# A change to a kernel

A Trainium2 kernel in raw Bass. Each change is traced through the code before it is run; then its result is given, and at the end why.

## The inputs

From the reference program:

~~~python
D_MODEL = 1024
BATCH = 1
SEQ = 512
DEPTH = 1
N_META = 16
D_MIX = D_MODEL
GLA_HEADS = 4
GLA_DK = D_MIX // 4 // GLA_HEADS
GLA_DV = D_MIX // 2 // GLA_HEADS
GLA_RANK = 16
GLA_TAU = 16.0
GLA_CHUNK = 64
GLA_PAD = GLA_CHUNK - N_META
SWA_HEADS = 8
SWA_KV_HEADS = 2
SWA_GROUP = SWA_HEADS // SWA_KV_HEADS
SWA_HD = D_MIX // 2 // SWA_HEADS
SWA_WINDOW = 128
SWA_BLOCK = 128
ROPE_DIM = SWA_HD // 4
ROPE_THETA = 500000.0
D_FF = 4 * D_MODEL
EPS = 1e-5
IN_SIZES = (GLA_HEADS * GLA_DK,
            GLA_HEADS * GLA_DK,
            GLA_HEADS * GLA_DV,
            GLA_HEADS * GLA_DV,
            GLA_RANK,
            SWA_HEADS * SWA_HD,
            SWA_KV_HEADS * SWA_HD,
            SWA_KV_HEADS * SWA_HD)
D_IN = sum(IN_SIZES)
CHUNK = 64
Q_BLOCK = 128
EPS_2 = 1e-6
DA_HEADS = 8
DA_HEAD_DIM = 64
DA_WIDTH = DA_HEADS * 2 * DA_HEAD_DIM
ROPE_THETA_2 = 10000.0
ML_HEADS = 4
ML_WIDTH = D_MODEL
ML_HEAD_DIM = ML_WIDTH // ML_HEADS
CONV_WIDTH = 4
D_FF_2 = 2816
def setup_inputs(seed=0):
    out = dict(first_inputs(seed))
    for name, value in second_inputs(seed + 1).items():
        if name != "x":
            out[name + "_2"] = value
    return out
def setup_inputs(seed=0):
    import zlib
    import numpy as np
    out = dict(_drawn_inputs(seed))
    spreads = {}
    factors = {'norm_mix_w': 2.874,
     'gla_norm_w': 5.855,
     'sinks': 64.0,
     'norm_ff_w': 3.049,
     'lambda_q1_2': 23.524,
     'lambda_k1_2': 64.0,
     'lambda_q2_2': 4.304,
     'lambda_k2_2': 2.802,
     'g_subln_2': 4.623,
     'conv_b_2': 8.0,
     'ml_skip_2': 8.0,
     'g_mlnorm_2': 7.05,
     'g_ff2_2': 3.032}
    for name, (base, spread) in spreads.items():
        noise = np.random.default_rng([zlib.crc32(name.encode()), seed]).standard_normal(out[name].shape)
        drawn = base * np.exp(spread * noise) if base else spread * noise
        out[name] = __import__('jax').numpy.asarray(drawn.astype(out[name].dtype))
    for name, factor in factors.items():
        out[name] = (out[name] * factor).astype(out[name].dtype)
    return out
~~~

## The kernel

This version passes the check below. Parts that the changes do not touch are left out, as marked.

~~~python
from contextlib import ExitStack
import numpy as np
import concourse.bass as bass
from concourse import mybir
F32 = mybir.dt.float32
F32R = mybir.dt.float32r
I32 = mybir.dt.int32
ALU = mybir.AluOpType
ACT = mybir.ActivationFunctionType
AX = mybir.AxisListType
P = 128
T = 512
META = 16
D = 1024
KT = D // P
NB = T // P
# ... lines 17 to 30 left out
STAGES, SPLITS, AHEAD = 3, 4, 3
# ... lines 32 to 43 left out
C_FF1 = C_OUT1 + KT
G_FF1 = DFF1 // (2 * P)
# ... lines 46 to 94 left out
def build(nc, t, out):
    ctx = ExitStack()
    with ctx:
# ... lines 98 to 101 left out
        bank = [ctx.enter_context(nc.psum_tensor(f"bank{b}", [P, T], F32)) for b in range(8)]
# ... lines 103 to 105 left out
        H = sb("H", [P, KT, T])
        xhi = sb("xhi", [P, KT, T], F32R)
        xlo = sb("xlo", [P, KT, T], F32R)
        mhi = sb("mhi", [P, KT, META], F32R)
        mlo = sb("mlo", [P, KT, META], F32R)
        hidhi = sb("hidhi", [P, 2, T], F32R)
# ... lines 112 to 131 left out
        def pc(name, k=0):
            return par[:, pcol[name] + k:pcol[name] + k + 1]
# ... lines 134 to 139 left out
        eps = sb("eps", [P, 2])
# ... lines 141 to 147 left out
        x_ready = sem("x_ready")
        hid_f32, hid_rounded, hid_ready = sem("hid_f32"), sem("hid_rounded"), sem("hid_ready")
        act_fn = sem("act_fn")
        acc_done, H_added = sem("acc_done"), sem("H_added")
        S = {}
        def s(name):
            if name not in S:
                S[name] = sem(name)
            return S[name]
# ... lines 157 to 165 left out
        def source(c):
# ... lines 167 to 171 left out
            if c < C_FF1:
                w, n0 = t["w_out"][0], (c - C_OUT1) * P
                half = D // 2
# ... lines 175 to 191 left out
        norm_g = {0: "norm_mix_w", 1: "norm_ff_w"}
        norm_eps = [EPS1] * 3 + [EPS2] * 4
        split_no = [0, 2, None, 3, 4, 10, None]
        split_last = [C_OUT1 - 1, C_FF1 - 1, C_FFA - 3, C_IN2 - 3, C_QKV - 1, C_QKV + 3, C_PA - 1, C_PB - 1,
                      C_OUT2 - 1, C_FFB - 1, CHUNKS - 3]
        H_base = {}
        n = 0
        for name, k in (("OUT1", KT), ("FF1", 8 * G_FF1), ("FFA", 8 * G_FF2), ("OUT2", KT), ("FFB", 8 * G_FF2)):
            H_base[name] = n
            n += k
        norm_H = [None, H_base["FF1"] - 8, H_base["FFA"] - 8, None, H_base["OUT2"] - 8, H_base["FFB"] - 8, n - 8]
        SUMMED = {1: 0, 2: 1, 4: 2, 5: 3}
# ... lines 204 to 210 stand in the diff
        PAR_T, META_T, PAR_OUT = KT + 1, KT + 6, 6
        def turned_at(kt):
            return PAR_T + kt + 1 + (kt >= 4)
        ss5, std5, rstd5 = (small[:, 232 + 5 * k:237 + 5 * k] for k in range(3))
        sqg, sqg_sum, std2 = [tl(26), tl(27)], tl(28), tl(31)
        sq = [tl(36), tl(37)]
        std, rstd = tl(38), tl(39)
        sq_sum = rstd
        u0 = [tl(27 + k) for k in range(4)]
        act_t = [tl(32), tl(33)]
        hid_t = [tl(34), tl(35)]
# ... lines 222 to 253 left out
        PT = tl(5, 6).rearrange("p (u q) -> p u q", u=6)
# ... lines 255 to 266 left out
        A, B, E = tiles(0, 8), tiles(8, 8), tiles(32, 8)
# ... lines 268 to 279 left out
        after = sb("after", [P, P])
# ... lines 281 to 310 left out
        def _(sp):
# ... lines 312 to 314 left out
            def load(c):
# ... lines 316 to 318 left out
                for src, at in parts:
# ... lines 320 to 322 left out
                    sp.dma_start(dst, src).then_inc(landed[c % STAGES], 16)
            def load_ffn(c0, i, static, steps):
                for j, src in enumerate(steps):
# ... lines 326 to 330 left out
                    sp.dma_start(dst, src).then_inc(landed[(static + j) % STAGES], 16)
# ... lines 332 to 342 left out
            load_ffn(C_FF1, 0, C_FF1, steps1(0))
            with sp.Fori(0, (G_FF1 - 1) // 3) as i:
                for m in range(3):
                    load_ffn(i * 12 + (C_FF1 + 4 + 4 * m), i, C_FF1 + 4 + 4 * m, steps1(i * 3 + (1 + m)))
# ... lines 347 to 356 left out
        def transfers(c):
            if C_OUT1 <= c < C_FF1:
# ... lines 359 to 365 left out
        extra = {st: sum(16 * (transfers(cc) - 1) for cc in range(C_FF1) if cc % STAGES == st) for st in range(STAGES)}
        def wait_landed(eng, c, static):
            st = static % STAGES
            if isinstance(c, int):
                eng.wait_ge(landed[st], landed_value(c))
            else:
                i, per, base = c
                eng.wait_ge(landed[st], i * (16 * per // STAGES) + ((base // STAGES + 1) * 16 + extra[st]))
        @block.scalar
        def _(act):
            link = Link(act, s("act_link"))
            A_ = nc.scalar.activation
            def hi(c, static=None):
                static = c if static is None else static
                if isinstance(c, int):
                    if c >= CHUNKS:
                        return
                    if c >= SPLITS:
                        act.wait_ge(chunk_done, c - SPLITS + 1)
                else:
                    i, per, base = c
                    act.wait_ge(chunk_done, i * per + (base - SPLITS + 1))
# ... lines 388 to 398 stand in the diff
            def square(k, kt):
                act.wait_ge(H_added, norm_H[k] + kt + 1)
                dst = sq[kt % 2]
                if k in SUMMED:
                    if kt == 0:
                        dst = sq_sum
                    elif kt >= 3:
                        act.wait_ge(s("sq_summed"), 5 * SUMMED[k] + kt - 2)
                elif kt >= 2:
                    act.wait_ge(s("sq_used"), kt - 1)
                A_(dst, H[:, kt, :], ACT.Square).then_inc(s("sq_ready"), 1)
            def square_gained(kt):
                if kt >= 3:
                    act.wait_ge(s("sqg_summed"), kt - 2)
                A_(sqg[kt % 2] if kt else sqg_sum, H[:, kt, :], ACT.Square, scale=pc("final_norm_w", kt)).then_inc(s("sqg_ready"), 1)
            def norm(k, first=0):
                for kt in range(first, KT):
                    square(k, kt)
                    if k == 2:
                        square_gained(kt)
                e = eps[:, 0:1] if norm_eps[k] == EPS1 else eps[:, 1:2]
                A_(small[:, 255:256], e, ACT.Sqrt)
                act.wait_ge(s("sq_used"), sq_used_end[k])
                if k == 2:
                    act.wait_ge(s("var23"), 1)
                    A_(std, std, ACT.Sqrt).then_inc(s("std_ready"), 1)
                    A_(std2, bank[7][:, :], ACT.Sqrt, scale=1.0 / D, bias=e).then_inc(s("std_ready"), 1)
                    k = 3
                else:
                    A_(std, bank[7][:, :], ACT.Sqrt, scale=1.0 / D, bias=e).then_inc(s("std_ready"), 1)
                for kt in range(KT):
                    act.wait_ge(s("u_ready"), 8 * split_seq[k] + kt + 1)
                    m = {3: 0, 4: 3, 5: 6}.get(k)
                    split_hi(split_no[k], kt, u0[kt % 4], 0.0 if m is None else mods[:, 8 * m + kt:8 * m + kt + 1])
            act.wait_ge(s("consts"), 1)
            A_(small[:, 255:256], eps[:, 0:1], ACT.Sqrt)
            for b in range(NB):
                act.wait_ge(s(f"x_loaded{b}"), 16)
                A_(xnorm[b], xrow[b], ACT.Square, accum_out=ss5[:, b:b + 1])
            act.wait_ge(s("meta_loaded"), 16)
            link(A_(mnorm, mrow, ACT.Square, accum_out=ss5[0:META, NB:NB + 1]))
            A_(std5, ss5, ACT.Sqrt, scale=1.0 / D, bias=eps[:, 0:1]).then_inc(s("std_ready"), 1)
            hi(0)
            for kt in range(5, KT):
                act.wait_ge(s("xt_done"), kt + 1)
                A_(H[:, kt, :], bank[kt % 4][:, :], ACT.Copy).then_inc(s("start_copied"), 1)
            act.wait_ge(s("xt_out"), PAR_OUT)
            for kt in range(KT):
                act.wait_ge(s("xt_done"), turned_at(kt))
                A_(xhi[:, kt, :], bank[4 + kt % 4][:, :], ACT.Copy, scale=pc("norm_mix_w", kt)).then_inc(s("x_rounded"), 1)
# ... lines 449 to 451 left out
            A_(mhi[:, :, :], um[:, :, :], ACT.Copy).then_inc(s("start_copied"), 1)
# ... lines 453 to 455 left out
            def level_decay(lv):
                act.wait_ge(s("diff_ready"), lv + 1)
                d = DE[lv % 2]
                A_(d, d, ACT.Exp, scale=1 / 16.0).then_inc(s("decay_ready"), 1)
            nmeta = 0
            for c, (name, c0) in enumerate(IN1):
# ... lines 462 to 498 left out
                if name == "sq" and j == 2:
                    act.wait_ge(s("sv_t"), 1)
                    A_(sv, bank[5][:, :].rearrange("p (b v) -> p b v", b=NB), ACT.Copy).then_inc(s("sv_out"), 1)
                if name == "gr" and j == 1:
                    level_decay(0)
                if name == "gr" and j == 0:
                    act.wait_ge(s("rot_zero"), 1)
                    act.wait_ge(s("in1_out"), c + 1)
                    for hb in (0, 64):
                        for x, y in ((0, 8), (8, 0)):
                            act.dma_start(rot[hb + x:hb + x + 8, :, :], sqk[hb + y:hb + y + 8, :, :]).then_inc(s("rot_in"), 16)
                            act.dma_start(skmrot[hb + x:hb + x + 8, :], skm[hb + y:hb + y + 8, :]).then_inc(s("rot_in"), 16)
                if c == 7:
# ... lines 512 to 518 left out
                    A_(e1m, e1m, ACT.Ln, bias=1.0).then_inc(s("softplus"), 1)
            def place(n):
# ... lines 521 to 523 left out
                for k0 in range(0, P, 2 * w):
                    for par_ in range(2):
                        for cp in range(2):
                            src = bank[4 * (n % 2) + 2 * par_ + cp][:, :].rearrange("p (c h i) -> p c h i", c=2, h=2)
# ... lines 528 to 539 left out
            A_(decay, gg[:, :, META + P - 1::P], ACT.Exp, scale=1 / 16.0).then_inc(s("kdecay_ready"), 1)
            act.wait_ge(s("kt_done"), 1)
            act.wait_ge(s("kd_made"), 1)
            for q in range(2):
                A_(kdT[:, 2 * q:2 * q + 2, :], bank[q][:, :].rearrange("p (c k) -> p c k", c=2), ACT.Copy)
            A_(kdmT, bank[2][0:META, 0:256], ACT.Copy)
            A_(svm, bank[2][0:META, 256:384], ACT.Copy)
            A_(vm, bank[3][0:META, :], ACT.Copy).then_inc(s("kt_out"), 1)
            A_(small[:, 255:256], eps[:, 0:1], ACT.Sqrt)
            for c in range(NB):
                act.wait_ge(s("o_done"), c + 1)
                for h in range(GH):
                    link(A_(tl(35)[:, 0:P], bank[c][:, h * P:(h + 1) * P], ACT.Square,
                            accum_out=ssg[:, c * GH + h:c * GH + h + 1]))
            A_(tl(35)[:, 0:1], ssg[:, 0:1], ACT.Copy).then_inc(s("oss"), 1)
            act.wait_ge(s("ovar"), 1)
            A_(rsg, ssg, ACT.Sqrt).then_inc(s("ostd"), 1)
            def sw_exp(b):
# ... lines 558 to 561 left out
                for u in range(SH):
                    link(A_(SW[m][:, u, k0:], SW[m][:, u, k0:], ACT.Exp, bias=nm[m][:, u:u + 1], accum_out=rs[m][:, u:u + 1]))
                A_(rs[m], rs[m], ACT.Copy).then_inc(s("sw_exp"), 1)
            sw_exp(0)
            sw_exp(1)
            for b in range(NB):
                if b:
                    act.wait_ge(s("sw_o"), b)
                for n, (g, kb) in enumerate(turns(b)):
                    act.wait_ge(s("sw_pt"), turned[b] + n + 1)
                    src, dst = bank[4 + (turned[b] + n) % 2], PT[:, 3 * g + kb, :]
                    if kb < 2:
                        ins = A_(dst, src[:, :], ACT.Copy)
                    else:
                        ins = A_(dst[0:META, :], src[0:META, :], ACT.Copy)
                    ins.then_inc(s("sw_pto"), 1)
                if b + 2 < NB:
                    sw_exp(b + 2)
            act.wait_ge(s("gla_mix"), NB)
            act.wait_ge(s("sw_mix"), NB)
            for kt in range(KT):
                split_hi(1, kt, mixo[:, kt, :])
            for c in range(C_OUT1, C_FF1):
# ... lines 585 to 598 stand in the diff
            def ffn2_group(g, base, hid0, chunk, last=False):
                hi(*chunk(0))
                for j in range(2):
                    act.wait_ge(chunk_done, 6 * g + (base + 2 * j + 1))
                    A_(act_t[j], bank[2 * j][:, :], ACT.Silu).then_inc(act_fn, 1)
                    hi(*chunk(1 + 2 * j))
                    act.wait_ge(hid_f32, 2 * g + (hid0 + j + 1))
                    A_(hidhi[:, j, :], hid_t[j], ACT.Copy).then_inc(hid_rounded, 1)
# ... lines 607 to 614 stand in the diff
                    ffn1_group(i * 3 + (1 + m), lambda j: ((i, 12, b0 + j), b0 + j))
            for g in range(G_FF1 - 3, G_FF1):
                ffn1_group(g, lambda j: (C_FF1 + 4 * g + j + AHEAD,), last=(g == G_FF1 - 1))
            norm(2)
            hi(C_FFA - 1 + AHEAD)
            ffn2_group(0, C_FFA, HID0["FFA"], lambda j: (C_FFA + j + AHEAD,))
# ... lines 621 to 624 left out
            for g in range(G_FF2 - 2, G_FF2):
                ffn2_group(g, C_FFA, HID0["FFA"], lambda j: (C_FFA + 6 * g + j + AHEAD,), last=(g == G_FF2 - 1))
            norm(4)
            hi(C_IN2 - 1 + AHEAD)
            act.wait_ge(s("rope_done"), 1)
            for i, name in enumerate(("c_cos2", "c_sin2")):
# ... lines 631 to 633 left out
            def rot_dma(bt):
                src = (A, B)[bt // 2][:, 4 * (bt % 2):4 * (bt % 2) + 4, :]
# ... lines 636 to 638 left out
                for r in (0, 64):
                    for a, b in ((0, 32), (32, 0)):
                        act.dma_start(rot2[bt][r + a:r + a + 32, :, :], src[r + b:r + b + 32, :, :])\
                            .then_inc(s(f"rot2_in{bt % 2}"), 16)
            for n, (name, c0) in enumerate(IN2):
# ... lines 644 to 651 left out
                if name == "q":
                    ins = A_(A[:, j, :], b, ACT.Copy, scale=AHD ** -0.5)
                elif name == "k":
                    ins = A_(B[:, j, :], b, ACT.Copy)
                else:
                    for x in range(2):
                        ins = A_(C[:, 2 * x:2 * x + 2, (j - 1) * P:(j + 1) * P],
                                 bank[(n - 1 + x) % 4][:, :].rearrange("p (b v) -> p b v", b=2), ACT.Copy)
# ... lines 660 to 663 left out
            def store_side(n, b):
# ... lines 665 to 668 left out
                A_(outst[n % 2], b, ACT.Copy).then_inc(s("side_out"), 1)
# ... lines 670 to 676 left out
            def group_out(g):
                b, hh = divmod(g, 2)
                act.wait_ge(s("oat_done"), g + 1)
                A_(A[:, 4 * hh:4 * hh + 4, b * P:(b + 1) * P], bank[7][:, :].rearrange("p (h q) -> p h q", h=4), ACT.Copy,
                   scale=sc[:, 63:64]).then_inc(s("ya_out"), 1)
            UNITS = NB * AH
            for i in range(UNITS + 1):
# ... lines 684 to 695 left out
                if i < UNITS:
# ... lines 697 to 701 left out
                    A_(amT[i % 2][:, 0:b + 1, :], bank[4][:, 0:N].rearrange("p (b q) -> p b q", q=P), ACT.Copy).then_inc(s("amt_out"), 1)
# ... lines 703 to 711 left out
            for m in range(3):
# ... lines 713 to 716 left out
                for pair in range(2):
                    c = C_QKV + 2 * m + pair
                    hi(c + AHEAD)
                    for q in range(4):
# ... lines 721 to 724 left out
                        A_((Ct, B, Dt)[m][:, 4 * pair + q, :], bank[q][:, :], ACT.Copy).then_inc(s("qkv_out"), 1)
# ... lines 726 to 733 left out
            A_(g8, g8, ACT.Identity, bias=b_if[:, 0:1]).then_inc(s("g8_ready"), 1)
# ... lines 735 to 739 left out
            A_(l4, l4, ACT.Ln, bias=1.0).then_inc(s("f_softplus"), 1)
            act.wait_ge(x_ready, 8 * 8)
            for i in range(8):
# ... lines 743 to 747 left out
                A_(heads, bank[i % 4][:, :].rearrange("p (h v) -> p h v", h=2), ACT.Copy).then_inc(s("vt_out"), 1)
            def pa_evac(n):
# ... lines 750 to 753 left out
                A_(pa_st, bank[pa_bank[n]][:, :], ACT.Copy).then_inc(s("pa_out"), 1)
# ... lines 755 to 759 left out
            def weights(h):
                for J in range(NB):
# ... lines 762 to 766 left out
                    A_(Wb[i % 2][:, 0:N], bank[i % 2][:, 0:N], ACT.Exp, bias=cT[:, 4 * J + h:4 * J + h + 1]).then_inc(s("wb_ready"), 1)
# ... lines 768 to 770 left out
            for h in range(MH):
# ... lines 772 to 777 left out
                A_(ssm[:, 4:5], ssm[:, 0:1], ACT.Copy).then_inc(s("mss"), 1)
# ... lines 779 to 819 left out
            A_(yss[:, 0:4], yss[:, 0:4], ACT.Sqrt, scale=1.0 / D, bias=eps[:, 1:2]).then_inc(s("ystd"), 1)
        @block.tensor
        def _(pe):
# ... lines 823 to 831 left out
            def project(c, out, static=None, filling=None):
                static = c if static is None else static
                wait_split(c)
                for kt in range(KT):
                    if filling is not None:
                        pe.wait_ge(x_ready, 8 * filling + kt + 1)
                    ins = three(out, *w(static, kt), xhi[:, kt, :], xlo[:, kt, :], kt == 0, kt == KT - 1)
                return ins
            def project_two(c, outs, filling, lag):
                wait_split(c)
                for step in range(KT + lag):
                    for n, kt in ((0, step), (1, step - lag)):
                        if not 0 <= kt < KT:
                            continue
                        if n == 0:
                            pe.wait_ge(x_ready, 8 * filling + kt + 1)
# ... lines 848 to 860 left out
            def norm(k, free):
                for semaphore, value in free:
                    pe.wait_ge(semaphore, value)
                if k in SUMMED:
                    pe.wait_ge(s("sq_summed"), 5 * SUMMED[k] + 5)
                    mm(bank[7][:, :], ones[:, :], sq_sum, start=True, stop=False).then_inc(s("sq_used"), 1)
                    if k == 2:
                        pe.wait_ge(s("sqg_summed"), 5)
                        mm(bank[6][:, :], ones[:, :], sqg_sum, start=True, stop=False).then_inc(s("sqg_used"), 1)
                    for m in range(2):
                        pe.wait_ge(s("sq_ready"), 8 * IDX[k] + 7 + m)
                        mm(bank[7][:, :], ones[:, :], sq[m], start=False, stop=(m == 1)).then_inc(s("sq_used"), 1)
                        if k == 2:
                            pe.wait_ge(s("sqg_ready"), 7 + m)
                            mm(bank[6][:, :], ones[:, :], sqg[m], start=False, stop=(m == 1)).then_inc(s("sqg_used"), 1)
# ... lines 876 to 899 left out
            def project_turning(c, out):
                wait_split(c)
                for kt in range(KT):
                    pe.wait_ge(x_ready, kt + 1)
# ... lines 904 to 995 left out
            def sw_scores(b):
                for n, h in enumerate(HEADS):
# ... lines 998 to 1007 left out
            for b in range(NB):
# ... lines 1009 to 1011 left out
                for n, (g, kb) in enumerate(turns(b)):
# ... lines 1013 to 1022 left out
                if b >= 2:
                    pe.wait_ge(s("sw_mix"), b - 1)
# ... lines 1025 to 1027 left out
                             else svm[:, 64 * g:64 * g + 64])
                        pt = PT[:, 3 * g + kb, :] if kb < 2 else PT[0:META, 3 * g + kb, :]
                        ins = mm(bank[6 + b % 2][64 * g:64 * g + 64, :], v, pt, start=(kb == (0 if b else 1)), stop=(kb == 2))
                ins.then_inc(s("sw_o"), 1)
            for c in range(C_OUT1, C_FF1):
                n = c - C_OUT1
# ... lines 1034 to 1040 stand in the diff
                    project_two(c0, [bank[0][:, :], bank[1][:, :]], filling, 2 if n1 == 2 else 0)
                for j in range(2 if first else 0, n1):
                    if not first:
                        pe.wait_ge(H_added, g * 8 + (hb - 8 + 4 + j + 1))
                    project(c0 + j, bank[j][:, :], static=st + j).then_inc(chunk_done, 1)
                def down(j, x):
                    ins = three(bank[(4 + x) % 8][:, :], *w(st + n1 + j, x), hidhi[:, j, :], hidlo[:, j, :], j == 0, j == 1)
                    if x == KT - 1:
                        ins.then_inc(chunk_done, 1)
                    elif j == 1:
                        ins.then_inc(acc_done, 1)
                if before_down is not None:
                    before_down()
                for j in range(2):
                    pe.wait_ge(hid_ready, g * 2 + (hid0 + j + 1))
                    wait_split(c0 + n1 + j)
# ... lines 1057 to 1069 stand in the diff
            def ada(m0, m1, out):
                pe.wait_ge(s("ada_acc"), m1)
                for q in range(8 * m0, 8 * m1):
                    ins = mm(out[:, q:q + 1], acc_ada[:, q * P:(q + 1) * P], ones[:, 0:1], start=True, stop=True)
                ins.then_inc(s("ada_done"), 1)
            pe.wait_ge(H_added, H_base["FFA"] - 4)
            ada(0, 1, bank[4])
            norm(2, [])
            ada(1, 3, bank[4])
            ada(3, 5, bank[5])
            ffn_group(0, C_FFA, 6, H_base["FFA"], HID0["FFA"], True, 3, C_FFA,
                      before_down=lambda: pe.wait_ge(s("mods_out"), 2))
            with pe.Fori(0, (G_FF2 - 1) // 2) as i:
                for m in range(2):
                    ffn_group(i * 2 + (1 + m), C_FFA, 6, H_base["FFA"], HID0["FFA"], False, None, C_FFA + 6 + 6 * m)
            norm(4, [(H_added, H_base["OUT2"] - 4)])
            ada(5, 9, bank[6])
            for n, (name, _) in enumerate(IN2):
# ... lines 1088 to 1160 left out
            for k in range(6):
# ... lines 1162 to 1164 left out
                for q in range(4):
# ... lines 1166 to 1168 left out
                    for kt in range(2):
                        if k % 4 == 0 or m == 0 or m == 2:
                            pe.wait_ge(x_ready, 8 * (5 if m < 2 else 6) + 2 * head + kt + 1)
# ... lines 1172 to 1184 left out
            def pa_chunk(n):
                project(C_PA + n, bank[pa_bank[n]][:, :], filling=7 if n == 0 else None).then_inc(chunk_done, 1)
# ... lines 1187 to 1199 left out
            def pb_part(n, part):
                wait_split(C_PB + n)
                for kt in part:
                    if n == 0:
                        pe.wait_ge(x_ready, 8 * 8 + kt + 1)
# ... lines 1205 to 1261 left out
            for n in range(KT):
                pe.wait_ge(s("merged"), KT) if n == 0 else None
                if n >= 4:
                    pe.wait_ge(H_added, H_base["OUT2"] + n - 3)
                project(C_OUT2 + n, bank[n % 4][:, :], filling=9 if n == 0 else None).then_inc(chunk_done, 1)
            norm(5, [])
            ffn_group(0, C_FFB, 6, H_base["FFB"], HID0["FFB"], True, 10, C_FFB)
            with pe.Fori(0, (G_FF2 - 1) // 2) as i:
                for m in range(2):
                    ffn_group(i * 2 + (1 + m), C_FFB, 6, H_base["FFB"], HID0["FFB"], False, None, C_FFB + 6 + 6 * m)
            for i in range(2 * NB):
                half, b = divmod(i, NB)
                if b == 0:
                    pe.wait_ge(H_added, H_base["FFB"] + 8 * (G_FF2 - 1) + 4 * (half + 1))
                for q in range(4):
                    ins = nc.tensor.transpose(bank[ybank(i)][:, q * P:(q + 1) * P], H[:, 4 * half + q, b * P:(b + 1) * P], ident[:, :])
                ins.then_inc(s("y_t"), 1)
        @block.vector
        def _(dve):
            V = nc.vector
            link = Link(dve, s("dve_link"))
            def lo(c, static=None):
                static = c if static is None else static
                if isinstance(c, int):
                    if c >= CHUNKS:
                        return
                    dve.wait_ge(chunk_hi, c + 1)
                else:
                    i, per, base = c
# ... lines 1291 to 1299 stand in the diff
                                                 op0=ALU.add, op1=ALU.subtract)
                ins.then_inc(x_ready, 1)
            def variance23():
                dve.wait_ge(s("sq_used"), sq_used_end[2])
                link(V.tensor_scalar(std, bank[7][:, :], EPS2 / D, EPS1 * EPS2, ALU.mult, ALU.add))
                dve.wait_ge(s("sqg_used"), 3)
                V.scalar_tensor_tensor(out=std, in0=bank[6][:, :], scalar=inv_d, in1=std, op0=ALU.mult, op1=ALU.add)\
                    .then_inc(s("var23"), 1)
            def rstd_of(k):
                dve.wait_ge(s("std_ready"), std_at[k])
                link(V.reciprocal(rstd, std))
            def norm(k, before_use=None):
                rstd_of(k)
                if before_use is not None:
                    before_use()
                gain = {3: lambda kt: gain23[:, kt:kt + 1], 4: lambda kt: gscale[:, 8 + kt:9 + kt],
                        5: lambda kt: gscale[:, 16 + kt:17 + kt]}.get(k) or (lambda kt: pc(norm_g[k], kt))
                seq = split_seq[k]
                m = {3: 0, 4: 3, 5: 6}.get(k)
                for kt in range(KT + 1):
                    if kt < KT:
                        if kt >= 4:
                            dve.wait_ge(x_ready, 8 * split_no[k] + kt - 3)
                        V.scalar_tensor_tensor(out=u0[kt % 4], in0=H[:, kt, :], scalar=gain(kt), in1=rstd,
                                               op0=ALU.mult, op1=ALU.mult).then_inc(s("u_ready"), 1)
                    if kt:
                        dve.wait_ge(s("u_ready"), 8 * seq + kt)
                        split_lo(split_no[k], kt - 1, u0[(kt - 1) % 4],
                                 None if m is None else mods[:, 8 * m + kt - 1:8 * m + kt])
            V.memset(ones[:, :], 1.0)
            V.memset(eps[:, 0:1], EPS1)
            V.memset(eps[:, 1:2], EPS2)
            V.memset(inv_d, 1.0 / D)
# ... lines 1333 to 1335 left out
            for kt in range(5):
                dve.wait_ge(s("xt_done"), kt + 1)
                V.tensor_copy(H[:, kt, :], bank[kt % 4][:, :]).then_inc(s("xt_out"), 1)
            dve.wait_ge(s("xt_done"), PAR_T)
            V.tensor_copy(par[:, :], bank[7][:, 0:196]).then_inc(s("xt_out"), 1)
            dve.wait_ge(s("std_ready"), std_at[0])
            link(V.reciprocal(rstd5, std5))
# ... lines 1343 to 1346 left out
            for kt in range(KT):
                dve.wait_ge(s("x_rounded"), kt + 1)
                V.scalar_tensor_tensor(out=xlo[:, kt, :], in0=bank[4 + kt % 4][:, :], scalar=pc("norm_mix_w", kt),
                                       in1=xhi[:, kt, :].bitcast(F32), op0=ALU.mult, op1=ALU.subtract).then_inc(x_ready, 1)
# ... lines 1351 to 1357 left out
            V.tensor_tensor(mlo[:, :, :], um[:, :, :], mhi[:, :, :].bitcast(F32), ALU.subtract).then_inc(s("xm_ready"), 1)
# ... lines 1359 to 1380 left out
            def diff(lv):
# ... lines 1382 to 1384 left out
                first, second = halves(bx, n)
# ... lines 1386 to 1388 left out
                V.tensor_tensor(d2, second, r, ALU.subtract).then_inc(s("diff_ready"), 1)
            def scale(lv):
# ... lines 1391 to 1422 left out
            def select(n):
# ... lines 1424 to 1427 left out
                for par_ in range(2):
                    for cp in range(2):
                        src = bank[4 * (n % 2) + 2 * par_ + cp][:, :].rearrange("p (c h i) -> p c h i", c=2, h=2)
                        link(V.copy_predicated(AT[:, 2 * cp:2 * cp + 2, par_::2, :], m, src))
                V.tensor_copy(sc[:, 58:59], sc[:, 1:2]).then_inc(s("selected"), 1)
            for lv in range(len(LEVELS)):
                if lv + 1 < len(LEVELS):
                    diff(lv + 1)
                else:
                    last = bx.rearrange("p j (c t) -> p j c t", c=NB)
                    V.tensor_tensor(DE[1].rearrange("p j (c t) -> p j c t", c=NB),
                                    last[:, :, :, P - 1:P].to_broadcast([P, 2, NB, P]), last, ALU.subtract)
                    V.tensor_tensor(e1m, gg[:, :, META - 1:META].to_broadcast([P, 2, META]), gg[:, :, 0:META],
                                    ALU.subtract).then_inc(s("kdiff_ready"), 1)
# ... lines 1442 to 1453 left out
            for n in range(NB):
                for j in range(2):
                    for hh in range(2):
                        r, c0 = slice(64 * hh, 64 * hh + 64), 128 * hh
                        src = bank[4 + n][r, j * 256 + c0:j * 256 + c0 + P]
# ... lines 1459 to 1474 left out
            for c in range(NB):
# ... lines 1476 to 1478 left out
                V.scalar_tensor_tensor(out=mixo[:, 0:4, c * P:(c + 1) * P], in0=bank[4 + c % 2][:, :].rearrange("p (h i) -> p h i", h=GH),
                                       scalar=pc("gla_norm_w"), in1=gr[:, :, c * P:(c + 1) * P],
# ... lines 1481 to 1484 left out
            def sw_mask(b):
# ... lines 1486 to 1488 left out
                for n, h in enumerate(HEADS):
# ... lines 1490 to 1495 left out
            def sw_mix(b):
                dve.wait_ge(s("sw_o"), b + 1)
                V.tensor_copy(mixo[:, 4:8, b * P:(b + 1) * P], bank[6 + b % 2][:, :].rearrange("p (i q) -> p i q", i=4)).then_inc(s("sw_mix"), 1)
            sw_mask(0)
            sw_mask(1)
            for b in range(NB):
# ... lines 1502 to 1504 left out
                link(V.reciprocal(rd, rd))
# ... lines 1506 to 1509 left out
                if b:
                    sw_mix(b - 1)
            sw_mix(NB - 1)
# ... lines 1513 to 1518 left out
            for kt in range(KT):
                split_lo(1, kt, mixo[:, kt, :])
            for c in range(C_OUT1, C_FF1):
                lo(c + AHEAD)
                n = c - C_OUT1
                dve.wait_ge(chunk_done, c + 1)
# ... lines 1525 to 1547 stand in the diff
                    else:
                        dve.wait_ge(chunk_done, g * per + (base + 2 * j + 2))
                        V.tensor_tensor(hid_t[j], bank[2 * j + 1][:, :], act_t[j], ALU.mult).then_inc(hid_f32, 1)
                    if per == 4:
                        dve.wait_ge(hid_f32, g * 2 + (hid0 + j + 1))
                    else:
                        lo(*chunk(1 + 2 * j))
# ... lines 1555 to 1574 stand in the diff
                a = pcol["b_ada_2"]
                link(V.tensor_tensor(mods[:, 8 * m0:8 * m1], src[:, 8 * m0:8 * m1], par[:, a + 8 * m0:a + 8 * m1], ALU.add))
                for n, name in names:
                    m = 3 * n + 1
                    link(V.scalar_tensor_tensor(out=gscale[:, 8 * n:8 * n + 8], in0=mods[:, 8 * m:8 * m + 8], scalar=one_col,
                                                in1=par[:, pcol[name]:pcol[name] + 8], op0=ALU.add, op1=ALU.mult))
# ... lines 1581 to 1586 left out
            norm(3, before_use=gains)
            lo(C_FFA - 1 + AHEAD)
            dve.wait_ge(s("std_ready"), std_at[2])
            link(V.reciprocal(rstd, std2))
            for kt in range(KT):
                ins = V.scalar_tensor_tensor(out=H[:, kt, :], in0=H[:, kt, :], scalar=pc("final_norm_w", kt), in1=rstd,
# ... lines 1593 to 1595 left out
            ffn_group(0, C_FFA, 6, lambda x: gate_half[:, x:x + 1], lambda j: (C_FFA + j + AHEAD,))
            with dve.Fori(0, (G_FF2 - 1) // 2 - 1) as i:
                for m in range(2):
                    b0 = C_FFA + 6 + 6 * m + AHEAD
                    ffn_group(i * 2 + (1 + m), C_FFA, 6, lambda x: gate_half[:, x:x + 1], lambda j: ((i, 12, b0 + j), b0 + j))
            for g in range(G_FF2 - 2, G_FF2):
                ffn_group(g, C_FFA, 6, lambda x: gate_half[:, x:x + 1], lambda j: ffn_chunk(C_FFA + 6 * g + j + AHEAD),
                          4 if g == G_FF2 - 1 else None)
            norm(4)
            lo(C_IN2 - 1 + AHEAD)
            modulation(5, 9, [(2, "g_ff2_2")], bank[6], 4)
            link(V.tensor_scalar(sc[:, 63:64], pc("g_subln_2"), 1.0 - LAMBDA_INIT, None, ALU.mult))
# ... lines 1608 to 1727 left out
            for h in range(MH):
# ... lines 1729 to 1738 left out
                V.reciprocal(rcol[:, 0:4], dcol[:, 0:4]).then_inc(s("mr_ready"), 1)
# ... lines 1740 to 1780 left out
            for n in range(KT):
                lo(C_OUT2 + n + AHEAD)
                dve.wait_ge(chunk_done, C_OUT2 + n + 1)
                V.scalar_tensor_tensor(out=H[:, n, :], in0=bank[n % 4][:, :], scalar=mods[:, 40 + n:41 + n], in1=H[:, n, :],
                                       op0=ALU.mult, op1=ALU.add).then_inc(H_added, 1)
                if n >= 3:
                    sum_square(5, n - 2)
            norm(5)
            ffn_group(0, C_FFB, 6, lambda x: gate_half[:, 8 + x:9 + x], lambda j: (C_FFB + j + AHEAD,))
            with dve.Fori(0, (G_FF2 - 3) // 2) as i:
                for m in range(2):
                    b0 = C_FFB + 6 + 6 * m + AHEAD
                    ffn_group(i * 2 + (1 + m), C_FFB, 6, lambda x: gate_half[:, 8 + x:9 + x], lambda j: ((i, 12, b0 + j), b0 + j))
            for g in range(G_FF2 - 2, G_FF2):
                ffn_group(g, C_FFB, 6, lambda x: gate_half[:, 8 + x:9 + x], lambda j: (C_FFB + 6 * g + j + AHEAD,))
# ... lines 1796 to 1799 left out
            link(V.reciprocal(yss[:, 4:8], yss[:, 0:4]))
# ... lines 1801 to 1806 left out
        def _(pool):
# ... lines 1808 to 1810 left out
            for name in PARAMS:
                rows = int(np.prod(t[name].shape)) // P
                src = t[name]
                while len(src.shape) > 1:
                    src = src.rearrange("a b -> (a b)") if len(src.shape) == 2 else src.rearrange("a b c -> (a b c)")
                src = src.rearrange("(r p) -> r p", p=P)
                dst = tl(10)[row:row + rows, 0:P] if name != "b_ada_2" else tl(11)[0:rows, 0:P]
                pool.dma_start(dst, src).then_inc(s("par_loaded"), 16)
# ... lines 1819 to 1824 left out
            for b in range(NB):
                pool.wait_ge(s(f"x_loaded{b}"), 16)
            pool.dma_start(tl(22, 2).bitcast(I32).rearrange("p (l i) -> p l i", l=8), t["c_levels"]).then_inc(s("const_loaded"), 16)
            pool.dma_start(window, t["c_window"]).then_inc(s("const_loaded"), 16)
            pool.dma_start(tabs[:, 0, :], t["c_cos1"]).then_inc(s("const_loaded"), 16)
            pool.dma_start(tabs[:, 1, :], t["c_sin1"]).then_inc(s("const_loaded"), 16)
# ... lines 1831 to 1837 stand in the diff
                m, kt = divmod(n, KT)
                pool.dma_start(st_ada[n % 3], t["w_ada_2"][0, kt * P:(kt + 1) * P, m * D:(m + 1) * D]).then_inc(ring[n % 3], 16)
            def gained_squares():
                for kt in range(1, KT - 2):
                    pool.wait_ge(s("sqg_ready"), kt + 1)
                    if kt > 1:
# ... lines 1844 to 1847 left out
            for n in range(total):
# ... lines 1849 to 1855 left out
                acc = acc_ada[:, m * D:(m + 1) * D]
# ... lines 1857 to 1863 left out
            def conv(n, x):
                w = lambda k: pc("conv_w_2", 8 * k + n)
                tmp = tabs[:, 0, 0:T]
                link(G.tensor_scalar(E[:, n, :], x, w(CONV - 1), pc("conv_b_2", n), ALU.mult, ALU.add))
# ... lines 1868 to 1873 left out
            for n, (name, _) in enumerate(SIDE):
# ... lines 1875 to 1908 left out
            pool.dma_start(grow, t["g_final_2"].rearrange("(o d) -> o d", o=1).to_broadcast([P, D])).then_inc(s("grow_in"), 16)
# ... lines 1910 to 1932 left out
~~~

## The check

Each version is built for the chip and then run in the instruction-level simulator with its race detector on. The run must end, and the outputs must be finite and agree with the reference within bounds. A version can fail by a data race, a semaphore race, a deadlock, NaN or inf, wrong values, a read of memory that it has not written, or a refusal by the build. The simulator fills memory that was never written with NaN and refuses most reads of bytes that still belong to an earlier tile.

## Change 1, to the kernel above

~~~diff
--- before.py
+++ after.py
@@ -204,7 +204,7 @@
         IDX = {1: 0, 2: 1, 4: 2, 5: 3}
         sq_used_end = {1: 3, 2: 6, 4: 9, 5: 12}
         std_at = {0: 1, 1: 2, 3: 3, 2: 4, 4: 5, 5: 6}
-        split_seq = {k: n for n, k in enumerate([1, 3, 4, 5])}
+        split_seq = {k: n for n, k in enumerate([3, 4, 5])}
         xrow = [tl(2 * b, 2) for b in range(NB)]
         xnorm = [tl(12 + 2 * b, 2) for b in range(NB)]
         mrow, mnorm = tl(8, 2)[0:META, :], tl(20, 2)[0:META, :]
@@ -388,11 +388,11 @@
                 wait_landed(act, c, static)
                 A_(whi[:, static % SPLITS, :], stage[:, static % STAGES, :], ACT.Copy).then_inc(chunk_hi, 1)
             act.dma_start(ident[:, :], t["c_ident"]).then_inc(s("ident_loaded"), 16)
-            def split_hi(n, kt, src, shift=0.0):
+            def split_hi(n, kt, src, shift=0.0, gain=1.0):
                 if n > 0 and kt == 0:
                     act.wait_ge(chunk_done, split_last[n - 1] + 1)
                 if isinstance(shift, float):
-                    ins = A_(xhi[:, kt, :], src, ACT.Copy)
+                    ins = A_(xhi[:, kt, :], src, ACT.Copy, scale=gain)
                 else:
                     ins = A_(xhi[:, kt, :], src, ACT.Identity, bias=shift)
                 ins.then_inc(s("x_rounded"), 1)
@@ -585,14 +585,20 @@
                 hi(c + AHEAD)
                 if c >= C_OUT1 + 2:
                     square(1, c - C_OUT1 - 2)
-            def ffn1_group(g, chunk, last=False):
+            def ffn1_group(g, chunk, last=False, before_third=None):
                 hi(*chunk(0))
                 for j in range(2):
                     act.wait_ge(chunk_done, 4 * g + (C_FF1 + j + 1))
                     A_(act_t[j], bank[j][:, :], ACT.Relu).then_inc(act_fn, 1)
-                    act.wait_ge(act_fn, 2 * g + (j + 1))
-                    A_(hidhi[:, j, :], act_t[j], ACT.Square).then_inc(hid_rounded, 1)
+                    if last:
+                        act.wait_ge(hid_f32, 2 * g + (j + 1))
+                        A_(hidhi[:, j, :], hid_t[j], ACT.Copy).then_inc(hid_rounded, 1)
+                    else:
+                        act.wait_ge(act_fn, 2 * g + (j + 1))
+                        A_(hidhi[:, j, :], act_t[j], ACT.Square).then_inc(hid_rounded, 1)
                     hi(*chunk(1 + j))
+                if before_third is not None:
+                    before_third()
                 if not last:
                     hi(*chunk(3))
             HID0 = {"FF1": 0, "FFA": 2 * G_FF1, "FFB": 2 * G_FF1 + 2 * G_FF2}
@@ -607,8 +613,16 @@
                     hi(*chunk(2 + 2 * j))
                 if not last:
                     hi(*chunk(5))
-            norm(1, KT - 2)
-            ffn1_group(0, lambda j: (C_FF1 + j + AHEAD,))
+            square(1, KT - 2)
+            for kt in range(KT):
+                act.wait_ge(H_added, norm_H[1] + kt + 1)
+                split_hi(split_no[1], kt, H[:, kt, :], gain=pc("norm_ff_w", kt))
+                if kt == 1:
+                    square(1, KT - 1)
+            def variance1():
+                act.wait_ge(s("sq_used"), sq_used_end[1])
+                A_(std, bank[7][:, :], ACT.Identity, scale=1.0 / D, bias=eps[:, 0:1]).then_inc(s("std_ready"), 1)
+            ffn1_group(0, lambda j: (C_FF1 + j + AHEAD,), before_third=variance1)
             with act.Fori(0, (G_FF1 - 1) // 3 - 1) as i:
                 for m in range(3):
                     b0 = C_FF1 + 4 + 4 * m + AHEAD
@@ -1034,7 +1048,7 @@
                 if n >= 4:
                     pe.wait_ge(H_added, n - 3)
                 project(c, bank[n % 4][:, :], filling=1 if n == 0 else None).then_inc(chunk_done, 1)
-            def ffn_group(g, base, per, hb, hid0, first, filling=None, static=None, before_down=None):
+            def ffn_group(g, base, per, hb, hid0, first, filling=None, static=None, before_down=None, before_bank7=None):
                 n1 = per - 2
                 c0, st = (g * per + base), static
                 if first:
@@ -1057,13 +1071,15 @@
                     for x in range(4):
                         if j == 0 and not first:
                             pe.wait_ge(H_added, g * 8 + (hb - 8 + x + 1))
+                        if j == 0 and x == 3 and before_bank7 is not None:
+                            before_bank7()
                         down(j, x)
                 for x in range(4, KT):
                     for j in range(2):
                         down(j, x)
             HID0 = {"FF1": 0, "FFA": 2 * G_FF1, "FFB": 2 * G_FF1 + 2 * G_FF2}
-            norm(1, [(s("sw_mix"), NB)])
-            ffn_group(0, C_FF1, 4, H_base["FF1"], 0, True, 2, C_FF1)
+            ffn_group(0, C_FF1, 4, H_base["FF1"], 0, True, 2, C_FF1, before_down=lambda: norm(1, [(s("sw_mix"), NB)]),
+                      before_bank7=lambda: pe.wait_ge(s("std_ready"), std_at[1]))
             with pe.Fori(0, (G_FF1 - 1) // 3) as i:
                 for m in range(3):
                     ffn_group(i * 3 + (1 + m), C_FF1, 4, H_base["FF1"], 0, False, None, C_FF1 + 4 + 4 * m)
@@ -1291,9 +1307,12 @@
                     dve.wait_ge(chunk_hi, i * per + (base + 1))
                 V.tensor_tensor(wlo[:, static % SPLITS, :], stage[:, static % STAGES, :],
                                 whi[:, static % SPLITS, :].bitcast(F32), ALU.subtract).then_inc(chunk_lo, 1)
-            def split_lo(n, kt, src, shift=None):
+            def split_lo(n, kt, src, shift=None, gain=None):
                 dve.wait_ge(s("x_rounded"), 8 * n + kt + 1)
-                if shift is None:
+                if gain is not None:
+                    ins = V.scalar_tensor_tensor(out=xlo[:, kt, :], in0=src, scalar=gain, in1=xhi[:, kt, :].bitcast(F32),
+                                                 op0=ALU.mult, op1=ALU.subtract)
+                elif shift is None:
                     ins = V.tensor_tensor(xlo[:, kt, :], src, xhi[:, kt, :].bitcast(F32), ALU.subtract)
                 else:
                     ins = V.scalar_tensor_tensor(out=xlo[:, kt, :], in0=src, scalar=shift, in1=xhi[:, kt, :].bitcast(F32),
@@ -1525,23 +1544,29 @@
                 V.tensor_tensor(H[:, n, :], H[:, n, :], bank[n % 4][:, :], ALU.add).then_inc(H_added, 1)
                 if n >= 3:
                     sum_square(1, n - 2)
-            def add_quad(g, base, per, quad, gate, then_norm=None):
+            def add_quad(g, base, per, quad, gate, then_norm=None, scale_down=False):
                 for x in range(4 * quad, 4 * quad + 4):
                     if x < KT - 1:
                         dve.wait_ge(acc_done, g * 7 + (acc0[base] + x + 1))
                     else:
                         dve.wait_ge(chunk_done, g * per + (base + per))
-                    V.scalar_tensor_tensor(out=H[:, x, :], in0=bank[(4 + x) % 8][:, :], scalar=gate(x), in1=H[:, x, :],
-                                           op0=ALU.mult, op1=ALU.add).then_inc(H_added, 1)
+                    ins = V.scalar_tensor_tensor(out=H[:, x, :], in0=bank[(4 + x) % 8][:, :], scalar=gate(x), in1=H[:, x, :],
+                                                 op0=ALU.mult, op1=ALU.add)
+                    if scale_down:
+                        link(ins)
+                        ins = V.tensor_tensor(H[:, x, :], H[:, x, :], std, ALU.mult)
+                    ins.then_inc(H_added, 1)
                     if then_norm is not None and 2 <= x < KT - 1:
                         sum_square(then_norm, x - 1)
             acc0 = {C_FF1: 0, C_FFA: 7 * G_FF1, C_FFB: 7 * (G_FF1 + G_FF2)}
             HID0 = {C_FF1: 0, C_FFA: 2 * G_FF1, C_FFB: 2 * G_FF1 + 2 * G_FF2}
-            def ffn_group(g, base, per, gate, chunk, then_norm=None):
+            def ffn_group(g, base, per, gate, chunk, then_norm=None, before_adds=None, scaled=False, scale_down=False):
                 hid0 = HID0[base]
                 lo(*chunk(0))
                 for j in range(2):
                     dve.wait_ge(act_fn, g * 2 + (hid0 + j + 1))
+                    if scaled:
+                        link(V.tensor_tensor(act_t[j], act_t[j], std, ALU.mult))
                     if per == 4:
                         V.scalar_tensor_tensor(out=hid_t[j], in0=bank[j][:, :], scalar=0.0, in1=act_t[j],
                                                op0=ALU.max, op1=ALU.mult).then_inc(hid_f32, 1)
@@ -1555,20 +1580,30 @@
                     dve.wait_ge(hid_rounded, g * 2 + (hid0 + j + 1))
                     V.tensor_tensor(hidlo[:, j, :], hid_t[j], hidhi[:, j, :].bitcast(F32), ALU.subtract).then_inc(hid_ready, 1)
                     lo(*chunk(2 + 2 * j if per == 6 else 1 + j))
-                add_quad(g, base, per, 0, gate, then_norm)
-                add_quad(g, base, per, 1, gate, then_norm)
+                if before_adds is not None:
+                    before_adds()
+                add_quad(g, base, per, 0, gate, then_norm, scale_down)
+                add_quad(g, base, per, 1, gate, then_norm, scale_down)
                 if then_norm is None:
                     lo(*chunk(per - 1))
             unit = lambda x: one_col
             ffn_chunk = lambda c: (c,)
-            norm(1)
-            ffn_group(0, C_FF1, 4, unit, lambda j: (C_FF1 + j + AHEAD,))
+            for kt in range(KT):
+                split_lo(split_no[1], kt, H[:, kt, :], gain=pc("norm_ff_w", kt))
+            def scale_up():
+                dve.wait_ge(s("std_ready"), std_at[1])
+                for kt in range(KT):
+                    ins = V.tensor_tensor(H[:, kt, :], H[:, kt, :], std, ALU.mult)
+                link(ins)
+            ffn_group(0, C_FF1, 4, unit, lambda j: (C_FF1 + j + AHEAD,), before_adds=scale_up)
+            link(V.reciprocal(std, std))
             with dve.Fori(0, (G_FF1 - 1) // 3 - 1) as i:
                 for m in range(3):
                     b0 = C_FF1 + 4 + 4 * m + AHEAD
                     ffn_group(i * 3 + (1 + m), C_FF1, 4, unit, lambda j: ((i, 12, b0 + j), b0 + j))
             for g in range(G_FF1 - 3, G_FF1):
-                ffn_group(g, C_FF1, 4, unit, lambda j: ffn_chunk(C_FF1 + 4 * g + j + AHEAD), 2 if g == G_FF1 - 1 else None)
+                ffn_group(g, C_FF1, 4, unit, lambda j: ffn_chunk(C_FF1 + 4 * g + j + AHEAD), 2 if g == G_FF1 - 1 else None,
+                          scaled=(g == G_FF1 - 1), scale_down=(g == G_FF1 - 2))
             variance23()
             def modulation(m0, m1, names, src, summed):
                 dve.wait_ge(s("ada_done"), summed)
@@ -1831,7 +1866,7 @@
             for j, name in enumerate(("lambda_q1_2", "lambda_k1_2", "lambda_q2_2", "lambda_k2_2")):
                 pool.dma_start(tl(25)[:, 64 * j:64 * j + 64], t[name].to_broadcast([P, 64])).then_inc(s("const_loaded"), 16)
             pool.wait_ge(s("silu_c"), 1)
-            pool.wait_ge(x_ready, 24)
+            pool.wait_ge(H_added, H_base["FF1"] + 1)
             ring = [s(f"ada_in{i}") for i in range(3)]
             total = 9 * KT
             def load(n):
~~~

### Trace

1. Hunks in order.
- `split_seq` drops k=1, so k=3,4,5 map to 0,1,2 on `u_ready`.
- `split_hi` gains a scale.
- `ffn1_group` (ACT): the last group copies `hid_t` into `hidhi`, and a `before_third` hook is added.
- ACT norm(1) is replaced by a raw split of H with `norm_ff_w`, and `variance1` puts mean square plus eps in `std` (tl(38)).
- PE moves norm(1) into `before_down` and waits on `std_ready` before bank 7.
- `split_lo` gains a gain.
- DVE gets `scale_down`, `scaled`, `scale_up` and a reciprocal of `std`.
- Pool waits on `H_added` 9 instead of `x_ready` 24.

2. Algebra. Let v = mean(H²)+eps and F(u) = W2·relu(W1·u)². The wanted result is H + F(u/√v) = H + F(u)/v. `scale_up` makes H·v, groups 0..14 add F_g(u), and group 14 then multiplies by 1/v. Group 15 has `act_t` multiplied by 1/v before the product, so its hidden value is relu²/v. G_FF1 = 4096/256 = 16. The DVE Fori runs (15//3)-1 = 4 trips of 3, which covers groups 1..12, and 13, 14, 15 are static. `scaled` is true for 15 and `scale_down` for 14. The sum comes out exact in form. `std` holds v (Identity, scale 1/D, bias `eps[:, 0:1]`, which is EPS1), not √v, as required.

3. Does group 15 take its high part from the scaled value? ACT waits `hid_f32` 2·15+j+1 and copies `hid_t[j]`. DVE waits `act_fn`, scales `act_t[j]` under `link`, writes `hid_t[j]` and increments `hid_f32`. It then waits `hid_rounded` before subtracting. No cycle forms: DVE needs only the Relu, which ACT issues first. The later `lo(chunk(1+j))` follows `hi(chunk(1+j))`, which ACT issues after its copy.

4. ACT order in the new split. H_base["OUT1"]=0 and H_base["FF1"]=8, so `norm_H[1]`=0. Squares 0..5 run in the OUT1 loop, then square 6 waits `sq_summed` 4 and `H_added` 7. The kt=0 split waits `H_added` 1 and chunk_done C_FF1, so PE no longer reads the old `xhi`. After kt=1, square 7 waits `sq_summed` 5. DVE issues sum_square(1,1..5) at n=3..7 of the OUT1 loop, needing squares up to 5 only. Nothing there depends on the split. kt=7 waits `H_added` 8, also given by that loop.

5. May PE overwrite banks 0 and 1 while DVE still adds OUT1 chunks 4 and 5? The old norm(1) on PE stood in front. Now project_two first waits `x_ready` 17. That increment comes from split_lo(2,0), which DVE issues after all eight OUT1 adds on a strict FIFO queue. The banks are free by then.

6. Same-engine reads on DVE. split_lo reads H[:,kt] written by DVE. It waits `x_rounded` 16+kt+1, which ACT raises only after waiting `H_added` kt+1, so a semaphore chain covers the read; this matters because the Trainium skill's Vector page says program order alone does not make a read after write safe. `scale_up` reads the same H, already covered. Its eight writes close with `link(ins)` on the last, before the adds. The reciprocal is linked. In `scale_down` the add is linked before the multiply. Group 15's add of the same H tile comes after waits on `act_fn` and `acc_done` fed by PE, which itself waited on later DVE increments.

7. Does bank 7 get reused early? PE's before_down waits `sw_mix` NB, then sums the squares into bank 7 and raises `sq_used` to 3. At j=0, x=3 it waits `std_ready` 2, raised by ACT's read of bank 7. Banks 4, 5 and 6 are written after the same `sw_mix` wait. There is no ACT-against-PE overlap on that bank.

8. Does that wait hang? Write C for C_FF1. PE at x=3 needs variance1. ACT reaches it after hi(C+3), hi(C+4) and hi(C+5), which wait chunk_done C, C+1 and C+2. The last OUT1 projection supplies the first, and the two projections supply the other two. The stage slot of C+5 was last used by C+2, whose `lo` is issued in the final OUT1 step (c+AHEAD = C+2); the SP waits are left out. ACT's Relus need only the projections. variance1 needs `sq_used` 3, which PE issues before the first down. hi(C+6), needing chunk_done C+3, sits after the hook. PE's first down needs `hid_ready` 1, and j=1 needs `hid_ready` 2 and the split of C+3. DVE supplies both before `before_adds`. The order closes.

9. Does H change under a reader? `scale_up` waits `std_ready` 2, behind all ACT splits and squares of H. DVE's own split_lo reads are covered by the same wait: PE waited `x_ready` 24 before raising `sq_used` 3, which ACT waits for before raising `std_ready` 2. PE does not read H there.

10. Counts. `std_ready` stays 1 for start, 2 for norm 1, then 3 and 4. `u_ready` now starts with norm 3 at seq 0. ACT maps k=2 to 3 and waits 8·0+kt+1, and DVE's norm(3) waits the same numbers. `H_added` still rises once per tile, because the linked first instruction carries only the link. Links lie outside the Fori. `x_ready` still receives 8 for split 2.

11. Lifetime of `std`. It must survive groups 0..15. Printed writers are norm 1, the reciprocal, then `variance23`, which DVE issues after group 15. `sq` uses tiles 36 and 37, `sq_sum` 39, `u0` 27..30, and `act_t` and `hid_t` 32..35. The tiles of `st_ada` and `acc_ada` are left out, so an overlap with 38 cannot be checked.

12. Pool's wait. `H_added` 9 follows DVE's `acc_done` 1 wait, and PE had waited `x_ready` 24 before that. So the new point is later than the old one and orders at least as much. Pool's product is needed by PE only after FF1, so no cycle appears.

13. Legality. The per-partition `scale` with Copy matches the start-up form with `norm_mix_w`. scalar_tensor_tensor on H and a bitcast `xhi` uses full-partition SBUF operands. Identity from PSUM with an SBUF bias is ordinary. Writing `hidhi` as F32R from Copy is the form ffn2_group uses. The magnitudes H·v are moderate and stay finite in fp32.

14. Weighing. No fault was followed to an end. The riskiest new access is the down product into bank 7 after ACT's variance read, closed by `before_bank7=lambda: pe.wait_ge(s("std_ready"), std_at[1])`. The remaining doubt is the long life of tl(38) against unseen tile maps. The forecast is a pass.

Verdict before the run: it passes the check (chance of passing: 84 in 100).

### Result

The version passed the check. It also gave the right result on a Trainium2 chip.

## Why change 1 passed

A near version failed with a data race:

~~~text
PsumBankConflict: PSUM bank conflict (core 0): Activation READ(bank7) and the earlier PE WRITE(bank7) both use PSUM bank 7, partitions 0-31, and nothing orders them: the earlier instruction is PE instruction #1438 and engine Activation is only synchronized with PE instructions through #1426.
Prior Instruction I-4589 :  PE Matmult out=[dt.float32@bank7_set:[[512, 128], [1, 512]]] in=[dt.float32r@hidhi_set:[[1024, 128], [1, 512]], dt.float32r@wlo_set+1408:[[4096, 128], [1, 128]]] start_tensor_calc=False stop_tensor_calc=False tile_size=(128, 128) tile_position=(0, 0) 
[cut]
~~~

From that version to this one:

~~~diff
--- before.py
+++ after.py
@@ -1049,5 +1049,5 @@
                     pe.wait_ge(H_added, n - 3)
                 project(c, bank[n % 4][:, :], filling=1 if n == 0 else None).then_inc(chunk_done, 1)
-            def ffn_group(g, base, per, hb, hid0, first, filling=None, static=None, before_down=None):
+            def ffn_group(g, base, per, hb, hid0, first, filling=None, static=None, before_down=None, before_bank7=None):
                 n1 = per - 2
                 c0, st = (g * per + base), static
@@ -1072,4 +1072,6 @@
                         if j == 0 and not first:
                             pe.wait_ge(H_added, g * 8 + (hb - 8 + x + 1))
+                        if j == 0 and x == 3 and before_bank7 is not None:
+                            before_bank7()
                         down(j, x)
                 for x in range(4, KT):
@@ -1077,5 +1079,6 @@
                         down(j, x)
             HID0 = {"FF1": 0, "FFA": 2 * G_FF1, "FFB": 2 * G_FF1 + 2 * G_FF2}
-            ffn_group(0, C_FF1, 4, H_base["FF1"], 0, True, 2, C_FF1, before_down=lambda: norm(1, [(s("sw_mix"), NB)]))
+            ffn_group(0, C_FF1, 4, H_base["FF1"], 0, True, 2, C_FF1, before_down=lambda: norm(1, [(s("sw_mix"), NB)]),
+                      before_bank7=lambda: pe.wait_ge(s("std_ready"), std_at[1]))
             with pe.Fori(0, (G_FF1 - 1) // 3) as i:
                 for m in range(3):
~~~

The weakest place is bank 7. PE's norm 1 sums the squares there, and ACT reads them late: `variance1` runs only after both Relu/`hidhi` rounds of group 0. Meanwhile the down products need the same bank, since x=3 gives (4+3)%8=7. At j=0 PE has waited only for `hid_ready` 1, which stands behind the first of those rounds, not behind the variance read.

The line that holds it is `pe.wait_ge(s("std_ready"), std_at[1])`, called at j=0, x=3. ACT raises `std_ready` to 2 on the instruction that reads bank 7.

The near version lacks exactly this hook. Its message names an Activation read of bank 7 against an earlier PE write with `hidhi` and `wlo` operands, PE #1438, with ACT synchronized only through #1426. The gap of 12 likely matches three matmuls each for x=0..3 after the last norm matmul, so #1438 is likely the third of x=3.

The deciding rule, from the PSUM skill page and the message, is that two engines on one bank and quadrant must be ordered. The wait adds no cycle: `variance1` needs only `sq_used` 3 and earlier projections, while `hi(*chunk(3))`, which needs the first down, stands after it.

The trace in hindsight. Steps 7 and 8 decided it: the bank 7 wait, and the proof that it cannot hang; step 14 named the same line. Recounted: `x_ready` 17, `sq_used` 3, `H_added` 9, chunk waits C to C+3, and four Fori trips covering groups 1 to 12 all hold. G_FF1 = 16 rests on the left-out DFF1, taken from D_FF. Step 8 left the SP waits unseen, and step 11 the tiles of `st_ada` and `acc_ada`; the passing run settles both for the simulator, and the right result on the chip agrees.

To carry over. When a change delays one engine's read of a PSUM bank past the point where PE reuses that bank, look for a PE wait on that read's own semaphore before the first new write, and check that the read does not itself depend on that write.
